# A change to a kernel

A Trainium2 kernel in raw Bass. Each change is traced through the code before it is run; then its result is given, and at the end why.

## The inputs

From the reference program:

~~~python
D_MODEL = 1024
BATCH = 1
SEQ = 256
DEPTH = 2
GRID_W = 64
CTX_LEN = 256
HEAD_DIM = 64
ATTN_SCALE = HEAD_DIM ** -0.5
BLOCK = 128
N_MIX_HEADS = D_MODEL // HEAD_DIM
A_HEADS = N_MIX_HEADS // 2
A_KV_HEADS = A_HEADS // 4
A_WINDOW = 128
B_HEADS = N_MIX_HEADS - A_HEADS
NA_KH_MAX = 8
NA_KW = 16
NA_QCOLS = 16
NA_KCOLS = 32
C_HEADS = D_MODEL // (2 * HEAD_DIM)
C_VDIM = 2 * HEAD_DIM
ROPE_THETA = 10000.0
ROPE_AXIS_DIM = HEAD_DIM // 2
FF_DIM = 256 * math.ceil(8 * D_MODEL / (3 * 256))
N_EXPERTS = 8
TOP_K = 2
EXPERT_FF = 7 * D_MODEL // 2
LN_EPS = 1e-5
N_EVEN = (DEPTH + 1) // 2
N_ODD = DEPTH // 2
DN_ALPHA = (2 * DEPTH) ** 0.25
DN_BETA = (8 * DEPTH) ** -0.25
MASK_VALUE = -1e30
A_Q = A_HEADS * HEAD_DIM
A_KV = A_KV_HEADS * HEAD_DIM
B_W = B_HEADS * HEAD_DIM
AB_SPLITS = [A_Q, A_Q + A_KV, A_Q + 2 * A_KV, A_Q + 2 * A_KV + B_W, A_Q + 2 * A_KV + 2 * B_W]
AB_IN = A_Q + 2 * A_KV + 3 * B_W
AB_OUT = A_Q + B_W
C_QK = C_HEADS * 2 * HEAD_DIM
~~~

The reference program's inputs, by name, type and shape:

~~~text
x: float32 [1, 256, 1024]
c: float32 [1, 1024]
ctx: float32 [1, 256, 1024]
c_ctx: float32 [1024]
w_mod: float32 [2, 1024, 6144]
b_mod: float32 [2, 6144]
ln_g: float32 [2, 2, 1024]
ln_b: float32 [2, 2, 1024]
w_in_ab: float32 [1, 1024, 2304]
w_out_ab: float32 [1, 1024, 1024]
sink_a: float32 [1, 8]
rpb_b: float32 [1, 8, 15, 31]
w_in_c: float32 [1, 1024, 3072]
w_out_c: float32 [1, 1024, 1024]
lam_c: float32 [1, 4, 64]
subln_c: float32 [1, 128]
w_ffn_up: float32 [1, 1024, 5632]
w_ffn_down: float32 [1, 2816, 1024]
w_router: float32 [1, 1024, 8]
w_exp_up: float32 [1, 8, 1024, 7168]
w_exp_down: float32 [1, 8, 3584, 1024]
~~~

## The kernel

This version passes the check below. Parts that the changes do not touch are left out, as marked.

~~~python
import math
from contextlib import ExitStack
import numpy as np
import concourse.bass as bass
from concourse import mybir
F32 = mybir.dt.float32
F32R = mybir.dt.float32r
U32 = mybir.dt.uint32
I32 = mybir.dt.int32
ALU = mybir.AluOpType
ACT = mybir.ActivationFunctionType
AX = mybir.AxisListType
P = 128
D = 1024
KT = D // P
SEQ = 256
CTX = 256
BLK = 4
TOK = BLK * P
DEPTH = 2
# ... lines 21 to 30 left out
FF = 2816
FT = FF // P
DU = 1 + (FT - 2) // 4
# ... lines 34 to 37 left out
ALPHA = (2 * DEPTH) ** 0.25
SCALE = HD ** -0.5
MASK = -1e30 / SCALE
LAM_INIT = 0.8 - 0.6 * math.exp(-0.3)
# ... lines 42 to 48 stand in the diff
DR = 2 * ROWS - 1
DC = 2 * NKW - 1
ZL = 2 * GRID_W - 1
C_ID, C_ROT, C_MA, C_MB, C_COS, C_SIN, C_IOTA, C_ADD = 0, 128, 256, 768, 832, 1088, 1344, 1352
C_ALL = 1354
NS = 3
BIG = 2 * P
SLOTS = BIG + NS * LANE
# ... lines 57 to 116 left out
def trunk(nc, x, ctx_in, vecs, consts, item_consts, w_mod, ln_g, ln_b, w_in_ab, w_out_ab, sink_a, rpb, w_in_c,
          w_out_c, lam_c, subln, w_up, w_down, w_router, w_eup, w_edown, out):
    ctx = ExitStack()
    with ctx:
        base = 16512
        def sb(name, shape, dt, off):
            return nc.alloc_sbuf_tensor_at(name, shape, dt, offset=base + off)
        def sem(name):
            return ctx.enter_context(nc.semaphore(name))
        K = 1024
# ... lines 127 to 133 stand in the diff
        CN = sb("CN", [P, C_ALL], F32, 112 * K)
        o = 112 * K + 5440
        assert 4 * C_ALL <= 5440
        ZERO = sb("ZERO", [P, 512], F32, o); o += 2048
        VT = sb("VT", [P, 160], F32, o); o += 640
        ST = sb("ST", [P, KT, LANE], F32, o); o += 1024
        MODC = sb("MODC", [P, DEPTH, 48, 2], F32, o); o += 768
# ... lines 141 to 143 left out
        SM = sb("SM", [P, 384], F32, o); o += 1536
        IDX = sb("IDX", [P, 2, 8], U32, o); o += 64
        R0 = 125 * K
        assert o <= R0, o
        F = sb("F", [P, KT, TOK], F32, R0)
        ROWS_PRE = sb("ROWS_PRE", [P, 2, 512], F32, R0 + 58 * K)
# ... lines 150 to 156 left out
        S = sb("S", [P, 2, 4, 512], F32, R0 + 58 * K)
        PT = sb("PT", [P, 2, 512], F32, R0 + 74 * K)
        PT0 = sb("PT0", [P, 4, 512], F32, R0 + 74 * K)
        OSB = sb("OSB", [P, D], F32, R0 + 78 * K)
        OSBX = sb("OSBX", [P, D], F32, R0 + 52 * K)
# ... lines 162 to 167 stand in the diff
        T = sb("T", [P, 2, 512], F32, R0 + 60 * K)
        GATE = sb("GATE", [P, 2, D], F32, R0 + 64 * K)
        LNR = sb("LNR", [P, 2, D], F32, R0 + 72 * K)
        TMP = sb("TMP", [P, 512], F32, R0 + 80 * K)
# ... lines 172 to 204 left out
        GS = sb("GS", [P, NS, EFT, LANE], F32, R0 + 40 * K)
# ... lines 206 to 211 left out
        CM = sb("CM", [P, CM_ALL], F32, R0 + 60 * K)
# ... lines 213 to 250 left out
        MODF = SM[:, 352:368].rearrange("p (g k) -> p g k", g=2)
        GW = SM[:, 224:240].rearrange("p (b e) -> p b e", b=2)
        PS = ctx.enter_context(nc.psum_tensor("PS", [P, 8, 512], F32))
# ... lines 254 to 262 stand in the diff
        def move_chunk(w, n0, kh):
            chunks.append(("m", w[kh * 512:(kh + 1) * 512, n0:n0 + 512].rearrange("(k p) n -> p k n", p=P)))
        wi = w_in_ab[0]
        for n0 in (0, 256, 512, 768, 1024, 1280, 1536):
            stat_chunk(wi, n0)
        move_chunk(wi, 1792, 0)
        move_chunk(wi, 1792, 1)
        C_OUT0 = len(chunks)
# ... lines 271 to 273 left out
        C_UP = len(chunks)
        for st in range(FT // 2):
            stat_chunk(w_up[0], st * 256)
            stat_chunk(w_up[0], FF + st * 256)
        C_DN = len(chunks)
# ... lines 279 to 294 left out
        loads = []
        m_next = 0
        for part in (("mod", 0), ("mod", 1), ("mod", 2), ("weight", 0), ("mod", 3), ("weight", 1),
# ... lines 298 to 308 stand in the diff
        pos = {key: i for i, key in enumerate(key for key in loads if key not in early)}
        def mod_block(n):
            return (0, 2, 1, 3)[n] if n < MOD_PRE else n % NB_MOD
        def raw(kind, c):
            if (kind, c) in early:
                return RAWF[:, c, :]
            return RAW[:, pos[kind, c] % RING, :]
        def landed(kind, c):
            if (kind, c) in early:
                return s_early[c], 16
            return s_landed[pos[kind, c] % RING], 16 * (pos[kind, c] // RING + 1)
        def kview(kind, t):
            k = {"s": 8, "m": 4, "h": 2}[kind]
            return t[:, 0:CW // 2 if kind == "h" else CW].rearrange("p (k n) -> p k n", k=k)
# ... lines 323 to 332 left out
        s_modused = sem("mod_chunk_used")
        s_hi = sem("weights_hi_ready")
        s_lo = sem("weights_lo_ready")
        s_khalf = sem("first_contraction_half_used")
        s_fold = sem("norm_rows_folded")
        s_vt = sem("vectors_transposed")
# ... lines 339 to 344 stand in the diff
        s_zp = sem("bias_pad_zeroed")
        s_zpl = sem("bias_pad_landed")
# ... lines 347 to 355 left out
        s_rope = sem("rope_done")
# ... lines 357 to 379 left out
        s_yread = sem("sublayer_out_read")
# ... lines 381 to 445 left out
        s_lam = sem("lambda_exp_input")
        s_lame = sem("lambda_exp_done")
# ... lines 448 to 454 stand in the diff
        def n_keys(l, b):
            return CTX if l == 0 and b < 2 else TOK
        def pts_before(gi):
            return 4 * gi if gi <= NG0 else 4 * NG0 + 2 * (gi - NG0)
# ... lines 459 to 468 left out
        y_read = [0, 8, 16, 20]
# ... lines 470 to 507 left out
        N_ROPE0, N_ROPE = 6, 6 + 16
        def projection(l):
# ... lines 510 to 527 left out
            c0 = 0 if l == 0 else C_IN1
# ... lines 529 to 571 left out
        def _(sp):
            sp.dma_start(VR[:, :], vecs[0:112, :]).then_inc(s_const, 16)
            sp.dma_start(VRN[:, :], vecs[112:160, :]).then_inc(s_const, 16)
            sp.dma_start(CN[:, :], consts).then_inc(s_const, 16)
            for b in range(2):
                sp.dma_start(X[:, b, :], ctx_in[0, b * P:(b + 1) * P, :]).then_inc(s_x, 16)
                sp.dma_start(X[:, 2 + b, :], x[0, b * P:(b + 1) * P, :]).then_inc(s_x, 16)
            def load_mod(m):
                l, nb, kh = m // N_MOD, mod_block(m // 2), m % 2
                sp.dma_start(raw("mod", m), w_mod[l, nb, kh]).then_inc(landed("mod", m)[0], 16)
            order_of = {v: k for k, v in pos.items()}
# ... lines 583 to 589 stand in the diff
                    kind, src = chunks[c]
                    sp.dma_start(kview(kind, raw(what, c)), src).then_inc(landed(what, c)[0], 16)
            sp.wait_ge(s_lo, C_MOE)
            sp.wait_ge(s_tab, 1)
            def load_experts(i, phase):
                e = {}
                for q, (who, what, st, h) in enumerate(order):
# ... lines 597 to 601 left out
                    if q >= MRING or not isinstance(i, int):
                        sp.wait_ge(*chunk_used(q - MRING, i))
# ... lines 604 to 607 left out
                    sp.dma_start(expert_raw(q), src.rearrange("e p n -> p (e n)")).then_inc(s_mland[q % MRING], 16)
# ... lines 609 to 614 left out
            sp.wait_ge(*chunk_used(2 - MRING, last_i + 1))
            sp.dma_start(LNR3[:, 0, :], ln_g[1, 1].partition_broadcast(P)).then_inc(s_lnr3, 16)
            sp.dma_start(LNR3[:, 1, :], ln_b[1, 1].partition_broadcast(P)).then_inc(s_lnr3, 16)
            for n, (b, half) in enumerate(((2, 0), (2, 1), (3, 0), (3, 1))):
                cols = slice(half * 512, (half + 1) * 512)
                sp.wait_ge(s_fin, n + 1)
                sp.dma_start(out[0, (b - 2) * P:(b - 1) * P, cols], X[:, b, cols]).then_inc(s_out, 16)
            sp.wait_ge(s_out, 64)
        @block.gpsimd
        def _(gp):
            gp.memset(ZP[:, :], 0.0).then_inc(s_zp, 1)
            gp.memset(ZERO[:, :], 0.0).then_inc(s_zero, 1)
            gp.memset(ST[:, :, 2:LANE], 0.0).then_inc(s_stz, 1)
# ... lines 628 to 635 left out
            gp.wait_ge(s_modused, 2 * MOD_PRE)
            rows = ZP[:, 0:ZL]
            gp.dma_start(fbias, rows.unsqueeze(1).to_broadcast([B_HEADS * DR, GRID_W, ZL])).then_inc(s_fb, 16)
# ... lines 639 to 659 left out
            for b in (2, 3):
# ... lines 661 to 666 left out
                gp.tensor_tensor(xb, xb, LNR[:, 1, :], ALU.add).then_inc(s_ln, 1)
# ... lines 668 to 671 left out
        def _(pe):
            mm = nc.tensor.matmul
# ... lines 674 to 679 left out
            nc.tensor.transpose(PS[:, 7, 112:160], VRN[:, :], CN[0:48, C_ID:C_ID + 48]).then_inc(s_vt, 1)
            def mod_columns(n, bank):
                pe.wait_ge(s_modrow, n + 1)
                for j in range(4):
                    at = (mod_block(n) * 4 + j) * 2
# ... lines 685 to 690 stand in the diff
                for k in range(4):
                    last = mm(PS[k * LANE:(k + 1) * LANE, bank, :], ST[:, kh * 4 + k, :], w[:, k, :],
                              start=(kh == 0), stop=(kh == 1))
                last.then_inc(s_modused, 1)
# ... lines 695 to 720 left out
            mod_columns(1, 2).then_inc(s_modcol, 1)
            pe.wait_ge(s_lo, 1)
            first_half(0, 0, 0, range(0, 2))
            pe.wait_ge(s_modrow, 1)
# ... lines 725 to 728 left out
            pe.wait_ge(s_modrow, 2)
            mod_half(3, 0, 7)
            mod_half(3, 1, 7)
            pe.wait_ge(s_lo, 2)
            first_half(2, 1, 0, range(0, 4))
            mod_columns(2, 3)
            mod_columns(3, 3).then_inc(s_modcol, 1)
# ... lines 736 to 754 left out
            def h_halves(h):
                for half in range(2):
                    for j in range(2):
                        b = 2 * half + j
                        pe.wait_ge(s_xh, ln_before[h - 1] + b + 1)
                        if j == 0:
                            pe.wait_ge(s_yread, y_read[h - 1] + 4 + 2 * half + 2)
                        for dt in range(KT):
                            bank, at = half_place(half, dt)
# ... lines 764 to 767 left out
            def gates(p):
                l, seg = p // 2, 2 if p % 2 == 0 else 5
                for s, st in ((0, 1), (1, 0)) if l == 0 else ((1, 0),):
                    for half in range(2):
                        for j in range(4):
                            col = MODC[:, l, seg * 8 + half * 4 + j, st:st + 1].to_broadcast([P, P])
                            last = nc.tensor.transpose(PS[:, gate_bank(p, s, half), j * P:(j + 1) * P], col, ident)
                        last.then_inc(s_gps, 1)
            def split_ready(c):
                pe.wait_ge(s_lo, c + 1)
                return c % 2
            def rope(l, i, tiles):
                for n, tt, j in rope_tiles(l, i):
                    pe.wait_ge(s_qdr, tiles)
                    if n >= 2:
                        pe.wait_ge(s_rope, n - 1)
                    mm(PS[:, 6 + n % 2, 0:SEQ], CN[:, C_ROT:C_ROT + P], tt[:, j, CTX:TOK],
                       start=True, stop=True).then_inc(s_rps, 1)
            def project(l):
# ... lines 787 to 806 left out
                def plain(n0):
                    return lambda W, w, k: kview("s", W[:, w, :])[:, k, n0:n0 + P]
                every, lat = slice(0, TOK), slice(CTX, TOK)
                if l == 0:
                    plan = ["q", "q", "a", "q", "q", "k", "k"]
# ... lines 812 to 817 stand in the diff
                        for b in range(BLK):
                            def fill(ps, b=b):
                                for k in range(KT):
                                    tk = slice(b * P, (b + 1) * P)
                                    last = mm3(ps, HH[:, k, tk], HL[:, k, tk], kview("s", WH[:, w, :])[:, k, :],
# ... lines 823 to 829 left out
                    if c > c0:
                        rope(l, c - c0 - 1, drained)
                    drained = t[0]
                    c += 1
                rope(l, c - c0 - 1, drained)
                for nh in range(1 if l == 0 else 2):
# ... lines 836 to 838 left out
                    for kh in range(2):
                        w = split_ready(c)
                        for b in range(BLK):
                            for k in range(4):
                                tk = slice(b * P, (b + 1) * P)
                                last = mm3(PS[:, tile_bank(l, t[0] + b), :], HH[:, kh * 4 + k, tk], HL[:, kh * 4 + k, tk],
                                           kview("m", WH[:, w, :])[:, k, :], kview("m", WL[:, w, :])[:, k, :],
                                           kh == 0 and k == 0, kh == 1 and k == 3)
                            if kh == 1:
# ... lines 848 to 853 stand in the diff
                gs = groups[0]
                pe.wait_ge(s_qdr, NT0)
                pe.wait_ge(s_rope, N_ROPE0)
# ... lines 857 to 887 left out
                    last.then_inc(s_ops, 1)
                scores(0, *gs[0], range(4))
# ... lines 890 to 907 stand in the diff
                    weigh(i, b, g, 1)
            def attention1():
                pe.wait_ge(s_qdr, NT0 + NT1)
                pe.wait_ge(s_rope, N_ROPE)
# ... lines 912 to 930 left out
                def weigh(i):
# ... lines 932 to 934 left out
                    pe.wait_ge(s_otr, NG0)
# ... lines 936 to 942 left out
                def turn_block(q):
                    pe.wait_ge(s_ob, q + 1)
                    pe.wait_ge(s_exp, 4 * (NG0 + NG1))
# ... lines 946 to 958 left out
                        turn_block(0)
                turn_block(1)
# ... lines 961 to 967 stand in the diff
                        pe.wait_ge(s_gate, 4 if l == 0 else 10)
                    for kh in range(2):
# ... lines 970 to 981 left out
            def ffn():
                c = C_UP
                for st in range(FT // 2):
                    if st == 1:
# ... lines 986 to 994 stand in the diff
                                    if k == 0:
                                        pe.wait_ge(s_hf, h_before[1] + KT)
                                last = mm3(PS[:, st % 2 * 4 + gu * 2 + j, :],
                                           kview("s", WH[:, w, :])[:, k, j * P:(j + 1) * P],
# ... lines 999 to 1002 left out
                pe.wait_ge(s_mul, FT - 2)
                for i, (nh, u, nk, k0) in enumerate(units):
                    w = split_ready(c)
# ... lines 1006 to 1012 stand in the diff
                        for k in range(nk):
                            last = mm3(PS[:, y_bank(1, nh, b), :], down_hi(i)[:, k, tk], down_lo(i)[:, k, tk],
                                       kview(kind, WH[:, w, :])[:, k, :], kview(kind, WL[:, w, :])[:, k, :],
                                       u == 0 and k == 0, u == DU - 1 and k == nk - 1)
                        if u == DU - 1:
# ... lines 1018 to 1046 stand in the diff
                for k in (0, 4, 1, 5, 2, 6, 3, 7):
                    if k < 4:
# ... lines 1049 to 1062 left out
                tri, one = CM[:, M_TRI:M_TRI + P], CM[:, M_ONE:M_ONE + P]
# ... lines 1064 to 1072 left out
                mm(PS[:, 2, 8:16], one, MASKS[:, 0, :], start=False, stop=True).then_inc(s_rk, 1)
                pe.wait_ge(s_pr, 1)
                mm(PS[0:NC, 3, 16:24], one[0:NC, 0:NC], CMPR, start=True, stop=True).then_inc(s_nd, 1)
                pe.wait_ge(s_pp, 1)
                mm(PS[0:NC, 3, 24:25], tri[0:NC, 0:NC], PRES, start=True, stop=True).then_inc(s_ix, 1)
# ... lines 1078 to 1080 left out
                mm(PS[0:1, 3, 72:72 + n], CM[0:NC, M_E:M_E + 1], CHOICE, start=True, stop=True).then_inc(s_tb, 1)
# ... lines 1082 to 1325 left out
        def _(act):
            fn = nc.scalar.activation
            done = [0]
            def split(upto):
                for c in range(done[0], min(upto, C_MOE)):
                    act.wait_ge(*landed("weight", c))
                    if c >= 2:
                        act.wait_ge(*used[c - 2])
                    fn(WH[:, c % 2, 0:width(c)], raw("weight", c)[:, 0:width(c)], ACT.Copy).then_inc(s_hi, 1)
                    done[0] = c + 1
            act.wait_ge(s_vtc, 1)
            for s in range(2):
                fn(ST[:, :, s], VT[:, 96 + 8 * s:104 + 8 * s], ACT.Silu).then_inc(s_silu, 1)
            def mod_row_out(n, bank):
                act.wait_ge(s_modused, 2 * n + 2)
                fn(mod_row(n), PS[:, bank, :].rearrange("p (j q) -> p j q", j=4), ACT.Copy)\
                    .then_inc(s_modrow, 1)
# ... lines 1343 to 1346 left out
            def modulate_first(half):
                act.wait_ge(s_xt, KT)
                act.wait_ge(s_modc, half + 1)
# ... lines 1350 to 1361 left out
            mod_row_out(2, 6)
            mod_row_out(3, 7)
# ... lines 1364 to 1370 stand in the diff
                        if h == 3 and s == 1:
                            continue
                        last = fn(F[:, dt, lo:lo + 256], PS[:, dt % 4, lo:lo + 256], ACT.Identity,
                                  bias=MODC[:, l, seg * 8 + dt, s:s + 1],
# ... lines 1375 to 1397 left out
            def attention0():
                gs = groups[0]
# ... lines 1400 to 1419 left out
                for i, (b, g) in enumerate(gs):
                    nk = n_keys(0, b)
                    for j in range(4):
                        n = 4 * i + j
                        act.wait_ge(s_ptp, n + 1)
# ... lines 1425 to 1432 stand in the diff
                            exps(i + 1, gs[i + 1][0], j)
                    block_hi(i)
            def attention1():
                def exps(i):
                    gi = NG0 + i
                    for j in range(4):
                        act.wait_ge(s_nm, NG0 + 4 * i + j + 1)
# ... lines 1440 to 1446 left out
                def squares(i):
                    q, g = i // 4, i % 4
                    act.wait_ge(s_osb, i + 1)
                    for h in range(2):
                        at = 2 * g + h
                        fn(TQ[:, :], osb1(q)[:, at * P:(at + 1) * P], ACT.Square,
                           accum_out=SS(q)[:, at:at + 1]).then_inc(s_sqa, 1)
# ... lines 1454 to 1479 left out
            def gates(p):
                n = (0, 4, 8, 10)[p]
                for s in ((0, 1) if p < 2 else (1,)):
                    for half in range(2):
                        act.wait_ge(s_gps, n + 1)
                        dst = GATE3 if p == 3 else GATE[:, s, :]
                        fn(dst[:, half * 512:(half + 1) * 512], PS[:, gate_bank(p, s, half), :], ACT.Copy)\
                            .then_inc(s_gate, 1)
                        n += 1
            def root_table():
                fn(SM[:, 247:248], CN[:, C_IOTA:C_IOTA + 1], ACT.Sqrt)
# ... lines 1491 to 1497 stand in the diff
                    act.wait_ge(s_rs, 4 * p + b + 1)
                    fn(X[:, b, :], X[:, b, :], ACT.Identity, bias=NMR[:, b:b + 1], scale=RS[:, b:b + 1])\
                        .then_inc(s_xh, 1)
                def modulate(half, dts):
                    for dt in dts:
                        act.wait_ge(s_hps, h_before[h] + half * KT + dt // 2 * 2 + 2)
                        bank, at = half_place(half, dt)
                        fn(F[:, dt, half * CTX:(half + 1) * CTX], PS[:, bank, at:at + CTX], ACT.Identity,
                           bias=MODC[:, l, seg * 8 + dt, 1 - half:2 - half],
                           scale=MODC[:, l, (seg + 1) * 8 + dt, 1 - half:2 - half]).then_inc(s_hf, 1)
# ... lines 1508 to 1521 left out
            def mixer(l):
# ... lines 1523 to 1528 left out
                c0 = C_OUT0 if l == 0 else C_OUT1
# ... lines 1530 to 1536 left out
            def product_hi(i):
                nh, u, nk, k0 = units[i]
                if i >= 2:
                    act.wait_ge(*used[C_DN + i - 2])
                act.wait_ge(s_mul, min(k0 + nk, FT))
                fn(down_hi(i)[:, 0:nk, :], GT[:, k0:k0 + nk, :], ACT.Copy).then_inc(s_gh, 1)
            for st in range(FT // 2):
                cg = C_UP + 2 * st
                split(cg + 2)
                for j in range(2):
# ... lines 1547 to 1549 left out
                    fn(T[:, j, :], PS[:, st % 2 * 4 + j, :], ACT.Silu).then_inc(s_silg, 1)
                    if j == 0:
                        split(cg + 3)
                split(cg + 4)
                if st == 3:
# ... lines 1555 to 1567 stand in the diff
            root_table()
            norm_halves(1)
            mixer(1)
            h_router()
            act.wait_ge(s_lp, 1)
# ... lines 1573 to 1577 left out
            def gathered(i, dt):
                act.wait_ge(s_gat, i * KT + (dt + 1))
                ps = PS[:, 7 if dt % 2 == 0 else 1, 0:SLOTS]
                shift, scale = MODC[:, 1, 24 + dt, 0:1], MODC[:, 1, 32 + dt, 0:1]
                fn(FE[:, dt, :], ps[:, 0:BIG], ACT.Identity, bias=shift, scale=scale)
                fn(FS[:, dt, :], ps[:, BIG:SLOTS], ACT.Identity, bias=shift, scale=scale).then_inc(s_gev, 1)
# ... lines 1584 to 1604 left out
            for kh in range(2):
                for dt in (4 * kh, 4 * kh + 1):
                    act.wait_ge(s_gat, 4 * kh + 2)
                    fn(FE[:, dt, :], PS[:, dt // 2, dt % 2 * BIG:(dt % 2 + 1) * BIG], ACT.Identity,
                       bias=MODC[:, 1, 24 + dt, 0:1], scale=MODC[:, 1, 32 + dt, 0:1]).then_inc(s_gev, 2)
# ... lines 1610 to 1712 left out
        def _(dve):
# ... lines 1714 to 1718 left out
            def link(ins):
                ins.then_inc(chain_sem[0], 1)
                chain[0] += 1
                dve.wait_ge(chain_sem[0], term[0] + chain[0])
            def split(upto):
                for c in range(done[0], min(upto, C_MOE)):
                    dve.wait_ge(s_hi, c + 1)
                    n = width(c)
                    v.tensor_tensor(WL[:, c % 2, 0:n], raw("weight", c)[:, 0:n], WH[:, c % 2, 0:n].bitcast(F32),
                                    ALU.subtract).then_inc(s_lo, 1)
                    done[0] = c + 1
            dve.wait_ge(s_vt, 1)
            v.tensor_copy(VT[:, :], PS[:, 7, 0:160]).then_inc(s_vtc, 1)
            dve.wait_ge(s_vtc, 1)
            for l in range(DEPTH):
                for seg in (1, 4):
# ... lines 1735 to 1748 stand in the diff
                pick = lambda t, s: t.rearrange("p (g a k s) -> p g a k s", g=2, a=2, s=s)[:, :, half, :, :]
                v.tensor_tensor(pick(MODC[:, 0, 0:16, :].rearrange("p n s -> p (n s)"), 2), pick(PS[:, bank, 0:32], 2),
                                pick(VT[:, 0:16], 1).to_broadcast([P, 2, 4, 2]), ALU.add).then_inc(s_modc, 1)
# ... lines 1752 to 1766 left out
            dve.wait_ge(s_modc, 1)
# ... lines 1768 to 1771 left out
            dve.wait_ge(s_modc, 2)
# ... lines 1773 to 1785 left out
            def fold(l, seg, j):
                g, b = (VT[:, 112 + 8 * (2 * j + r):120 + 8 * (2 * j + r)].unsqueeze(2).to_broadcast([P, KT, 2])
                        for r in range(2))
                shift, scale = (MODC[:, l, 8 * (seg + r):8 * (seg + r + 1), :] for r in range(2))
                tmp = SM[:, 368:384].rearrange("p (k s) -> p k s", s=2)
                link(v.tensor_tensor(tmp, scale, b, ALU.mult))
                link(v.tensor_tensor(shift, shift, tmp, ALU.add))
                return v.tensor_tensor(scale, scale, g, ALU.mult)
# ... lines 1794 to 1801 left out
            def spread(p, b):
# ... lines 1803 to 1806 left out
                v.tensor_tensor(xb, xb, LNR[:, 1, :], ALU.add).then_inc(s_ln, 1)
# ... lines 1808 to 1818 left out
            def attention0():
                gs = groups[0]
                n_sink = [0]
                dve.wait_ge(s_zero, 1)
                def front(gi, b, g):
                    nk = n_keys(0, b)
                    two = b >= 2
                    for j in range(4):
# ... lines 1827 to 1831 left out
                        if two:
                            add = CN[:, C_MA + (b - 2) * SEQ:C_MA + (b - 1) * SEQ] if g < 2 else \
# ... lines 1834 to 1881 left out
                link(v.tensor_scalar(LAM, LAM, -LAM_INIT, None, ALU.add))
                for i, (b, g) in enumerate(gs):
                    if i + 1 < len(gs):
# ... lines 1885 to 1899 stand in the diff
                    for j in range(4):
                        dve.wait_ge(s_sc, 4 * gi + j + 1)
# ... lines 1902 to 1917 left out
                def back(i):
                    gi, g = NG0 + i, i % 4
                    dve.wait_ge(s_ops, 2 * NG0 + i + 1)
                    r = RI(gi).rearrange("p (h i) -> p h i", i=2)
                    v.tensor_tensor(osb1(i // 4)[:, g * 256:(g + 1) * 256].rearrange("p (h d) -> p h d", h=2),
                                    PS[:, 4 + i % 2, 0:256].rearrange("p (h d) -> p h d", h=2),
                                    r[:, :, 0:1].to_broadcast([P, 2, P]), ALU.mult).then_inc(s_osb, 1)
                def mean_squares(q):
                    dve.wait_ge(s_sqa, 8 * (q + 1))
                    v.tensor_scalar(SS(q), SS(q), 1.0 / P, EPS, ALU.mult, ALU.add).then_inc(s_ssq, 1)
# ... lines 1928 to 1933 left out
                def block_lo(q):
                    b = 2 + q
                    for half in range(2):
                        dve.wait_ge(s_oth, NG0 + 2 * q + half + 1)
# ... lines 1938 to 1964 left out
            def residual_block(p, nh, b, between=None):
# ... lines 1966 to 1978 left out
                v.scalar_tensor_tensor(X[:, b, half], X[:, b, half], ALPHA, tmp[:, :],
                                       ALU.mult, ALU.add).then_inc(s_yread, 1)
                dve.wait_ge(s_yread, y_read[p] + nh * len(bs) + i + 1)
                link(v.bn_stats(ST6[:, i, nh * 6:nh * 6 + 6], X[:, b, half]))
            def norm_halves(p):
                def variance(b):
                    link(v.bn_aggr(MV[:, b, :], ST6[:, b, :]))
                    v.tensor_scalar(SV[:, b:b + 1], MV[:, b, 1:2], EPS, None, ALU.add).then_inc(s_var, 1)
# ... lines 1987 to 1998 left out
            def norm_router():
                def variance(b):
                    link(v.bn_aggr(MV[:, b, :], ST6[:, b - 2, :]))
                    v.tensor_scalar(SV[:, b:b + 1], MV[:, b, 1:2], EPS, None, ALU.add).then_inc(s_var, 1)
# ... lines 2003 to 2012 left out
                for dt in range(4, KT):
                    dve.wait_ge(s_hps, h_before[3] + 4)
                    v.tensor_scalar(F[:, dt, CTX:TOK].rearrange("p (b q) -> p b q", b=2),
                                    PS[:, 2:4, (dt - 4) * P:(dt - 3) * P], MODF[:, 1, dt:dt + 1], MODF[:, 0, dt:dt + 1],
                                    ALU.mult, ALU.add).then_inc(s_hfv, 1)
# ... lines 2018 to 2023 left out
            def mixer(l):
                for i, (c, _) in enumerate(projection(l)):
# ... lines 2026 to 2028 left out
                    if l == 1 and 2 <= i < 2 + BLK:
# ... lines 2030 to 2035 stand in the diff
                else:
                    attention1()
                c0 = C_OUT0 if l == 0 else C_OUT1
# ... lines 2039 to 2050 left out
            def product_lo(i):
                nh, u, nk, k0 = units[i]
                dve.wait_ge(s_gh, i + 1)
                if i == 1:
                    dve.wait_ge(s_up, 2 * FT)
                v.tensor_tensor(down_lo(i)[:, 0:nk, :], GT[:, k0:k0 + nk, :], down_hi(i)[:, 0:nk, :].bitcast(F32),
                                ALU.subtract).then_inc(s_gl, 1)
# ... lines 2058 to 2063 stand in the diff
                        split(cg + 4)
                    dve.wait_ge(s_silg, 2 * st + j + 1)
                    dve.wait_ge(s_up, 4 * st + 3 + j)
                    v.tensor_tensor(GT[:, 2 * st + j, :], T[:, j, :], PS[:, st % 2 * 4 + 2 + j, :],
                                    ALU.mult).then_inc(s_mul, 1)
                if 1 <= st <= BLK:
                    spread(0, st - 1)
# ... lines 2071 to 2092 stand in the diff
            v.memset(SM[:, 245:246], 0.0).then_inc(s_y, 10)
            v.memset(SM[:, 246:247], 0.0).then_inc(s_sused, SPI)
# ... lines 2095 to 2104 left out
            v.tensor_tensor(MASKS, OH[:, :, 0, :], OH[:, :, 1, :], ALU.add).then_inc(s_rm, 1)
            dve.wait_ge(s_rm, 1)
            parts = lambda m: m.rearrange("p b (e t) -> p b e t", t=PARTS)
            v.tensor_copy(parts(MASKP), MASKS.unsqueeze(3).to_broadcast([P, 2, NE, PARTS])).then_inc(s_rm, 1)
# ... lines 2109 to 2234 left out
            def phases(i):
# ... lines 2236 to 2264 left out
                def small_product(st, j):
                    gs = GS[:, j, 4 * st:4 * st + 4, :]
# ... lines 2267 to 2327 left out
def kernel(**inputs):
# ... lines 2329 to 2342 left out
    for name in INPUTS:
        a = given[name]
        arrays["in_" + name] = a
        args.append(nc.dram_tensor("in_" + name, a.shape, mybir.dt.from_np(a.dtype), kind="ExternalInput").ap())
    args.append(nc.dram_tensor("out_0", (1, SEQ, D), F32, kind="ExternalOutput").ap())
    trunk(nc, *args)
    return run_bass_kernel_spmd(nc, [arrays], core_ids=[0]).results[0]["out_0"]
~~~

## The check

Each version is built for the chip and then run in the instruction-level simulator with its race detector on. The run must end, and the outputs must be finite and agree with the reference within bounds. A version can fail by a data race, a semaphore race, a deadlock, NaN or inf, wrong values, a read of memory that it has not written, or a refusal by the build. The simulator fills memory that was never written with NaN and refuses most reads of bytes that still belong to an earlier tile. The race detector takes semaphore waits and drains, with what follows from them, as order. Queue order serves between TensorE's matmuls and transposes, except in the row-tile case below; on another engine it does not order a compute instruction's write after an earlier compute instruction's read, whatever the distance. It also counts as data races, when nothing orders them, two engines on one PSUM bank and 32-partition quadrant, reads included; two matmuls from different row tiles of one tiling mode into one bank and quadrant; and two Pool instructions in which different Q7 cores both read or both write the same 16 partitions, the cores being counted from each operand's start partition. A wait on an engine's compute instruction covers its earlier compute instructions. Most reads of SBUF or PSUM bytes last written under another tensor's name are refused, padding included.

## Change 1, to the kernel above

~~~diff
--- before.py
+++ after.py
@@ -42,7 +42,7 @@
 CW = 2048
 NB_MOD = 6 * D // 512
 N_MOD = NB_MOD * 2
-MOD_PRE, MOD_ATT, MOD_DOWN = 4, 13, (5, 2)
+MOD_PRE, MOD_IN, MOD_UP, MOD_DN = 4, 6, FT // 2, 3
 LANE = 32
 RING = 4
 MRING = 8
@@ -127,7 +127,6 @@
         X = sb("X", [P, BLK, D], F32, 0)
         HH = sb("HH", [P, KT, TOK], F32R, 16 * K)
         HL = sb("HL", [P, KT, TOK], F32R, 32 * K)
-        ROWS_AT = sb("ROWS_AT", [P, KT, TOK], F32, 32 * K)
         RAW = sb("RAW", [P, RING, CW], F32, 48 * K)
         WH = sb("WH", [P, 2, CW], F32R, 80 * K)
         WL = sb("WL", [P, 2, CW], F32R, 96 * K)
@@ -162,6 +161,8 @@
         VR = sb("VR", [112, P], F32, R0 + 62 * K)
         VRN = sb("VRN", [48, P], F32, R0 + 62 * K + 512)
         ZP = sb("ZP", [B_HEADS * DR, ZL + 1], F32, R0 + 64 * K)
+        MSUM_IN = sb("MSUM_IN", [P, 2, 2, 512], F32, R0 + 66 * K)
+        MSUM_UP = sb("MSUM_UP", [P, 2, 2, 512], F32, R0 + 64 * K)
         GT = sb("GT", [P, FT, TOK], F32, R0)
         GH = sb("GH", [P, 2, 4, TOK], F32R, R0 + 44 * K)
         GL = sb("GL", [P, 2, 4, TOK], F32R, 16 * K)
@@ -254,9 +255,13 @@
         fbias = nc.dram_tensor("bias_rows", [B_HEADS * DR, GRID_W, ZL], F32, kind="Internal").ap()
         ident = CN[:, C_ID:C_ID + P]
         def mod_row(n):
-            if n < MOD_PRE:
-                return ROWS_PRE[:, n % 2, :].rearrange("p (j q) -> p j q", j=4)
-            return ROWS_AT[:, n % 2 * 4:n % 2 * 4 + 4, TOK - P:TOK]
+            return ROWS_PRE[:, n % 2, :].rearrange("p (j q) -> p j q", j=4)
+        def mod_sum(n):
+            if n < MOD_PRE + MOD_IN:
+                return MSUM_IN[:, n % 2, :, :]
+            if n < MOD_PRE + MOD_IN + MOD_UP:
+                return MSUM_UP[:, n % 2, :, :]
+            return T
         chunks = []
         def stat_chunk(w, n0):
             chunks.append(("s", w[:, n0:n0 + 256].rearrange("(k p) n -> p k n", p=P)))
@@ -298,11 +303,16 @@
                      ("mod", 4), ("mod", 5), ("mod", 6), ("mod", 7)):
             loads.append(part)
             m_next += part[0] == "mod"
+        mod_in = {2: (8, 9), 3: (10, 11), 4: (12, 13), 5: (14,), 6: (15, 16), 7: (17,), 8: (18, 19)}
+        mod_down = {0: (42,), 1: (43,), 4: (44,), 5: (45,), 8: (46,), 9: (47,)}
+        mod_after = {i + 1: ms for i, ms in mod_in.items()}
+        mod_after.update({C_UP + 2 * st + 3: (20 + 2 * st, 21 + 2 * st) for st in range(MOD_UP)})
+        mod_after.update({C_DN + i + 2: ms for i, ms in mod_down.items()})
         for c in range(2, C_MOE):
             loads.append(("weight", c))
-            rows_here = {C_OUT0: MOD_ATT, C_DN + DU + 2: 1, C_DN + DU + 3: 1}.get(c, int(C_DN < c <= C_DN + MOD_DOWN[0]))
-            for _ in range(2 * rows_here):
-                loads.append(("mod", m_next))
+            for m in mod_after.get(c, ()):
+                assert m == m_next
+                loads.append(("mod", m))
                 m_next += 1
         assert m_next == DEPTH * N_MOD
         early = [("weight", 0), ("weight", 1)]
@@ -339,6 +349,9 @@
         s_vtc = sem("vectors_copied")
         s_silu = sem("silu_c_ready")
         s_modrow = sem("mod_row_copied")
+        s_macc = sem("mod_products_added")
+        s_madd = sem("mod_chunk_added")
+        s_mblk = sem("mod_block_summed")
         s_modcol = sem("mod_columns_in_psum")
         s_modc = sem("mod_columns_ready")
         s_zero = sem("zero_tile_ready")
@@ -448,7 +461,7 @@
         s_dve = sem("vector_chain")
         groups = [[(b, g) for b in range(4) for g in range(4)], [(b, g) for b in (2, 3) for g in range(4)]]
         NG0 = len(groups[0])
-        assert MOD_ATT <= NG0 - 3 and MOD_PRE + MOD_ATT + sum(MOD_DOWN) == DEPTH * NB_MOD
+        assert MOD_PRE + MOD_IN + MOD_UP + MOD_DN == DEPTH * NB_MOD
         g_base = [0, NG0]
         pt_base = [0, 4 * NG0]
         NPT = 4 * NG0 + 2 * len(groups[1])
@@ -583,7 +596,12 @@
             for what, c in loads:
                 if (what, c) not in early and pos[what, c] >= RING:
                     before, cb = order_of[pos[what, c] - RING]
-                    sp.wait_ge(s_lo if before == "weight" else s_modused, cb + 1)
+                    if before == "weight":
+                        sp.wait_ge(s_lo, cb + 1)
+                    elif cb < 2 * MOD_PRE:
+                        sp.wait_ge(s_modused, cb + 1)
+                    else:
+                        sp.wait_ge(s_madd, cb - 2 * MOD_PRE + 1)
                 if what == "mod":
                     load_mod(c)
                 else:
@@ -685,6 +703,18 @@
                     last = mm(PS[:, bank, at:at + 2], mod_row(n)[:, j, :], CN[:, C_ADD:C_ADD + 2],
                               start=True, stop=True)
                 return last
+            col_batches = [2]
+            def sum_columns(n, bank):
+                pe.wait_ge(s_mblk, n - MOD_PRE + 1)
+                pe.wait_ge(s_modc, col_batches[0])
+                one = CN[:, C_IOTA + 1:C_IOTA + 2]
+                for j in range(4):
+                    at = (mod_block(n) * 4 + j) * 2
+                    for s in range(2):
+                        last = mm(PS[:, bank, at + s:at + s + 1], mod_sum(n)[:, s, j * P:(j + 1) * P], one,
+                                  start=True, stop=True)
+                last.then_inc(s_modcol, 1)
+                col_batches[0] += 1
             def mod_half(n, kh, bank):
                 pe.wait_ge(*landed("mod", 2 * n + kh))
                 w = kview("m", raw("mod", 2 * n + kh))
@@ -812,6 +842,9 @@
                 else:
                     plan = ["q"] * 4 + ["k"] * 4
                 for kind in plan:
+                    if l == 0 and 4 <= c - c0 < 7:
+                        pe.wait_ge(s_rope, N_ROPE0)
+                        sum_columns(MOD_PRE + c - c0 - 4, 6)
                     w = split_ready(c)
                     if kind == "a":
                         tile(TOK, standing(w, plain(0), every))
@@ -848,6 +881,9 @@
                                 last.then_inc(s_qps, 1)
                         if kh == 0:
                             last.then_inc(s_khalf, 1)
+                        if l == 0:
+                            for n in ((7,), (8, 9))[kh]:
+                                sum_columns(n, 6)
                         c += 1
                     t[0] += BLK
             def attention0():
@@ -890,18 +926,9 @@
                 for i, (b, g) in enumerate(gs):
                     if i + 1 < len(gs):
                         scores(i + 1, *gs[i + 1], (0, 1))
-                    if 1 <= i <= MOD_ATT:
-                        if i >= 2:
-                            pe.wait_ge(s_modc, i + 1)
-                        mod_columns(MOD_PRE + i - 1, 6).then_inc(s_modcol, 1)
-                    if i < MOD_ATT:
-                        mod_half(MOD_PRE + i, 0, 7)
-                    if i + 1 < len(gs):
                         scores(i + 1, *gs[i + 1], (2, 3))
                     turn(i, b, g, 0)
                     turn(i, b, g, 1)
-                    if i < MOD_ATT:
-                        mod_half(MOD_PRE + i, 1, 7)
                     turn(i, b, g, 2)
                     turn(i, b, g, 3)
                     weigh(i, b, g, 0)
@@ -961,7 +988,7 @@
             def project_out(l):
                 c = C_OUT0 if l == 0 else C_OUT1
                 pe.wait_ge(s_otr, 16 if l == 0 else 20)
-                pe.wait_ge(s_modc, 2 + MOD_ATT + 2 * l)
+                pe.wait_ge(s_modc, 2 + MOD_IN + (MOD_UP + MOD_DN) * l)
                 gates(2 * l)
                 for nh in range(2):
                     if nh == 1:
@@ -986,9 +1013,12 @@
                         pe.wait_ge(s_hf, h_before[2])
                     if st >= 2:
                         pe.wait_ge(s_mul, 2 * (st - 1))
+                        sum_columns(MOD_PRE + MOD_IN + st - 2, st % 2 * 4 + 3)
                     for gu in range(2):
                         w = split_ready(c)
                         for j in range(2):
+                            if st >= 2 and (gu, j) == (1, 1):
+                                pe.wait_ge(s_modc, col_batches[0])
                             for k in range(KT):
                                 if (st, gu, j) == (0, 0, 0) and k % 2 == 0:
                                     pe.wait_ge(s_hr, KT + KT // 2 + k // 2 + 1)
@@ -1006,7 +1036,7 @@
                     pe.wait_ge(s_gl, i + 1)
                     if i == DU:
                         pe.wait_ge(s_gate, 8)
-                        pe.wait_ge(s_modc, 3 + MOD_ATT)
+                        pe.wait_ge(s_modc, col_batches[0])
                     kind = chunks[c][0]
                     for b in range(BLK):
                         tk = slice(b * P, (b + 1) * P)
@@ -1018,29 +1048,20 @@
                             last.then_inc(s_dn, 1)
                     if u < DU - 1:
                         last.then_inc(s_dn, 1)
-                    if i == 0:
+                    if i == 2:
                         pe.wait_ge(s_mul, FT)
+                        for n in (MOD_UP - 2, MOD_UP - 1):
+                            sum_columns(MOD_PRE + MOD_IN + n, 0)
+                        pe.wait_ge(s_modc, col_batches[0])
                         gates(1)
-                    if 1 <= i <= MOD_DOWN[0]:
-                        n = MOD_PRE + MOD_ATT + i - 1
+                    if i == 4:
                         pe.wait_ge(s_gate, 8)
-                        if i >= 3:
-                            pe.wait_ge(s_modrow, n - 1)
-                        for kh in range(2):
-                            mod_half(n, kh, i % 2)
-                        if i >= 2:
-                            mod_columns(n - 1, 2)
-                        if i == MOD_DOWN[0]:
-                            mod_columns(n, 2).then_inc(s_modcol, 1)
-                    if DU + 2 <= i < DU + 2 + MOD_DOWN[1]:
-                        n = DEPTH * NB_MOD - MOD_DOWN[1] + i - DU - 2
-                        pe.wait_ge(s_yread, y_read[1] + 3)
-                        for kh in range(2):
-                            mod_half(n, kh, 4 + n % 2)
-                    if DU + 3 <= i < DU + 3 + MOD_DOWN[1]:
-                        last = mod_columns(DEPTH * NB_MOD - MOD_DOWN[1] + i - DU - 3, 6)
-                        if i == DU + 2 + MOD_DOWN[1]:
-                            last.then_inc(s_modcol, 1)
+                        sum_columns(21, 2)
+                    if i == 8:
+                        pe.wait_ge(s_yread, y_read[1] + 4)
+                        sum_columns(22, 6)
+                    if i == 11:
+                        sum_columns(23, 6)
                     c += 1
             def router():
                 pe.wait_ge(s_wr, 16)
@@ -1364,7 +1385,6 @@
             modulate_first(1)
             def h_phase(h):
                 l, seg = h // 2, 3 * (h % 2)
-                act.wait_ge(s_modc, 4 + MOD_ATT)
                 for dt in range(KT):
                     act.wait_ge(s_hps, h_before[h] + dt + 1)
                     for s, lo in ((1, 0), (0, CTX)):
@@ -1425,8 +1445,6 @@
                         if i >= 1 and j % 2 == 0:
                             act.wait_ge(s_ops, 2 * (i - 1) + j // 2 + 1)
                         fn(PT0[:, j, 0:nk], PS[:, 2 + n % 2, 0:nk], ACT.Copy).then_inc(s_ptc, 1)
-                        if j == 1 and i < MOD_ATT:
-                            mod_row_out(MOD_PRE + i, 7)
                     if i + 1 < len(gs):
                         sinks(i + 1, gs[i + 1][1])
                         for j in range(4):
@@ -1491,7 +1509,7 @@
             def norm_halves(p):
                 h = p + 1
                 l, seg = h // 2, 3 * (h % 2)
-                act.wait_ge(s_fold, 1)
+                act.wait_ge(s_fold, p + 1)
                 def block(b):
                     act.wait_ge(s_var, 4 * p + b + 1)
                     fn(SQ[:, b:b + 1], SV[:, b:b + 1], ACT.Sqrt).then_inc(s_std, 1)
@@ -1555,13 +1573,8 @@
                     for i in range(2):
                         product_hi(i)
             for i in range(len(units)):
-                if i == 0:
+                if i == 2:
                     gates(1)
-                if 1 <= i <= MOD_DOWN[0]:
-                    mod_row_out(MOD_PRE + MOD_ATT + i - 1, i % 2)
-                if DU + 2 <= i < DU + 2 + MOD_DOWN[1]:
-                    n = DEPTH * NB_MOD - MOD_DOWN[1] + i - DU - 2
-                    mod_row_out(n, 4 + n % 2)
                 split(min(C_DN + i + 3, C_IN1 + 1))
                 if i + 2 < len(units):
                     product_hi(i + 2)
@@ -1735,14 +1748,32 @@
                     at = VT[:, l * 48 + seg * 8:l * 48 + seg * 8 + 8]
                     link(v.tensor_scalar(at, at, 1.0, None, ALU.add))
             mod_batches = [0]
-            def mod_columns(n0, n1, bank):
+            adds = [0]
+            def mod_products(m):
+                n, kh = divmod(m, 2)
+                w = kview("m", raw("mod", m))
+                dve.wait_ge(*landed("mod", m))
+                for k in range(4):
+                    for s in range(2):
+                        acc, by = mod_sum(n)[:, s, :], ST[:, 4 * kh + k, s:s + 1]
+                        if (kh, k) == (0, 0):
+                            ins = v.tensor_scalar(acc, w[:, k, :], by, None, ALU.mult)
+                        else:
+                            dve.wait_ge(s_macc, adds[0] - 1)
+                            ins = v.scalar_tensor_tensor(acc, w[:, k, :], by, acc, ALU.mult, ALU.add)
+                        ins.then_inc(s_macc, 1)
+                        adds[0] += 1
+                dve.wait_ge(s_macc, adds[0])
+                v.memset(SM[:, 248 + kh:249 + kh], 0.0).then_inc(s_madd if kh == 0 else s_mblk, 1)
+                if kh == 1:
+                    v.memset(SM[:, 250:251], 0.0).then_inc(s_madd, 1)
+            def sum_columns(n, bank):
                 mod_batches[0] += 1
                 dve.wait_ge(s_modcol, mod_batches[0])
-                l, nb = divmod(n0, NB_MOD)
-                nb, ne = nb * 4, (nb + n1 - n0) * 4
-                ps = PS[:, bank, nb * 2:ne * 2].rearrange("p (n s) -> p n s", s=2)
-                v.tensor_tensor(MODC[:, l, nb:ne, :], ps, VT[:, l * 48 + nb:l * 48 + ne].unsqueeze(2)
-                                .to_broadcast([P, ne - nb, 2]), ALU.add).then_inc(s_modc, 1)
+                l, nb = n // NB_MOD, n % NB_MOD * 4
+                ps = PS[:, bank, nb * 2:nb * 2 + 8].rearrange("p (n s) -> p n s", s=2)
+                v.tensor_tensor(MODC[:, l, nb:nb + 4, :], ps, VT[:, l * 48 + nb:l * 48 + nb + 4].unsqueeze(2)
+                                .to_broadcast([P, 4, 2]), ALU.add).then_inc(s_modc, 1)
             def first_columns(half, bank):
                 mod_batches[0] += 1
                 dve.wait_ge(s_modcol, mod_batches[0])
@@ -1885,15 +1916,11 @@
                         front(i + 1, *gs[i + 1])
                     if i >= 1:
                         block_lo(i - 1)
-                    if 1 <= i <= MOD_ATT:
-                        n = MOD_PRE + i - 1
-                        mod_columns(n, n + 1, 6)
                     if i + 1 < len(gs):
                         normalise(i + 1)
                 block_lo(NG0 - 1)
-                dve.wait_ge(s_modc, 2 + MOD_ATT)
-                fold(0, 3, 0)
-                fold(1, 0, 1).then_inc(s_fold, 1)
+                dve.wait_ge(s_modc, 2 + MOD_IN)
+                fold(0, 3, 0).then_inc(s_fold, 1)
             def attention1():
                 def front(i):
                     gi = NG0 + i
@@ -2030,6 +2057,16 @@
                         spread(1, i - 2)
                     if l == 0 and i == 5:
                         mask_biases()
+                    if l == 0 and i in (4, 5, 6):
+                        sum_columns(i, 6)
+                    if l == 0 and i == 8:
+                        sum_columns(7, 6)
+                    if l == 0:
+                        for m in mod_in.get(i, ()):
+                            mod_products(m)
+                if l == 0:
+                    sum_columns(8, 6)
+                    sum_columns(9, 6)
                 dve.wait_ge(s_rope, N_ROPE0 if l == 0 else N_ROPE)
                 if l == 0:
                     attention0()
@@ -2058,6 +2095,8 @@
             mixer(0)
             for st in range(FT // 2):
                 cg = C_UP + 2 * st
+                if st >= 2:
+                    sum_columns(MOD_PRE + MOD_IN + st - 2, st % 2 * 4 + 3)
                 split(cg + 3)
                 for j in range(2):
                     if j == 1:
@@ -2071,22 +2110,32 @@
                 if st == 5:
                     dve.wait_ge(s_mul, 2 * st + 2)
                     product_lo(0)
+                if st == 0:
+                    dve.wait_ge(s_yread, y_read[1])
+                for m in range(20 + 2 * st, 22 + 2 * st):
+                    mod_products(m)
             product_lo(1)
             for i in range(len(units)):
                 split(min(C_DN + i + 3, C_IN1 + 1))
                 if i + 2 < len(units):
                     product_lo(i + 2)
-                if i == MOD_DOWN[0] - 1:
-                    n = MOD_PRE + MOD_ATT
-                    mod_columns(n, n + MOD_DOWN[0], 2)
+                if i == 2:
+                    for n in (MOD_UP - 2, MOD_UP - 1):
+                        sum_columns(MOD_PRE + MOD_IN + n, 0)
+                if i == 3:
+                    fold(1, 0, 1).then_inc(s_fold, 1)
+                if i == 4:
+                    sum_columns(21, 2)
                 if i == DU:
                     dve.wait_ge(s_ln, 4)
                     residual(1, 0)
-                if i == DU + 3:
-                    n = DEPTH * NB_MOD
-                    mod_columns(n - MOD_DOWN[1], n, 6)
-                    dve.wait_ge(s_modc, 3 + MOD_ATT)
+                if i == 8:
+                    sum_columns(22, 6)
                     fold_router()
+                if i == 11:
+                    sum_columns(23, 6)
+                for m in mod_down.get(i, ()):
+                    mod_products(m)
             norm_halves(1)
             mixer(1)
             v.memset(SM[:, 244:245], 0.0).then_inc(s_blo, BPI)
~~~

### Trace

1. The hunks, in order.
- Constants: `MOD_PRE, MOD_IN, MOD_UP, MOD_DN = 4, 6, 11, 3`, since FT = 22.
- Buffers: `ROWS_AT` goes. `MSUM_IN` (R0+66K, 8 KiB) and `MSUM_UP` (R0+64K, 8 KiB) come, and `mod_sum` gives `T` from block 21 on.
- Loads: mod chunks 8 to 47 are re-placed by `mod_in`, the UP rule and `mod_down`.
- Semaphores: `s_macc`, `s_madd`, `s_mblk` are added.
- SP: ring release of late mod chunks is by `s_madd`.
- PE: `sum_columns` (fp32 matmuls with N = 1) runs in projection 0 (bank 6), in the FFN (bank `st%2*4+3`) and in the down phase (banks 0, 2, 6). The mod work leaves attention 0, and `gates(1)` moves from i = 0 to i = 2.
- ACT: `gates(1)` moves to i == 2, mod row copies go, and `s_fold` is waited per p.
- DVE: `mod_products` and a per-block `sum_columns` are added. Folds move, and the second comes at i == 3 of the down loop.

2. Block arithmetic. 4 + 6 + 11 + 3 = 24 = DEPTH * NB_MOD. IN holds blocks 4 to 9, UP 10 to 20, DN 21 to 23. `mod_in` covers chunks 8 to 19, UP 20 to 41, `mod_down` 42 to 47. The load assertion `m == m_next` holds in that order.

3. Is the product accumulation ordered on DVE? Operation a waits `s_macc >= a - 1`, so operations 0 to a-2 are complete, and a-2 is the previous one with the same s. The scalar `ST[:, 4*kh+k, s:s+1]` is a legal [P, 1] operand. The closing wait on `adds[0]` precedes `s_mblk`. The chain is ordered, and it also covers earlier DVE reads such as those of T.

4. Are the two sum slots reused safely in IN? Block 6 (i = 4) reuses block 4's slot after `sum_columns(4)` at i = 4. Block 7 starts at i = 5 after sum 5, block 8 at i = 6 after sum 6, and block 9 at i = 8 after sum 7. Each DVE sum waits for `s_modcol`, which the PE raises after reading the slot. Every reuse follows its read.

5. Bank 6 in projection 0. The PE waits `s_rope >= 6` before the first sum, so both rope banks have been read. `pe.wait_ge(s_modc, col_batches[0])` keeps each new write behind DVE's previous read. The DVE code that raises `s_rope` is left out, so its place in the loop cannot be checked here.

6. SP ring around the IN loads. Sample: W5 waits for m9 (`s_madd >= 2`, DVE i = 2), W6 for m11 (4, i = 3), W9 for m15 (8, i = 6). These fit a split that reaches chunk i+1 at trip i. The line holding that split is left out.

7. FFN. At st = 2 the PE waits `s_mul >= 2`, then sums block 10 into bank 3. That needs `s_mblk >= 7`, which DVE gives at the end of st = 0. DVE reads it at the start of st = 2, and the PE waits `s_modc` before (gu, j) = (1, 1) overwrites the bank. At st = 10 block 18 goes the same way. MSUM_UP lies over GATE; at st = 0 DVE first waits `s_yread >= y_read[1]`, which follows the earlier residual's use of it. After st = 10, blocks 4 to 18 have been added: `s_modc` = 2 + 15 = 17. Blocks 19 and 20 are summed in MSUM_UP, not yet in columns.

8. Down phase, moved `gates(1)`. Which chunks has ACT split when it reaches i == 2? At st = 10, `split(cg + 4)` with cg = C_UP + 20 gives C_DN + 2. Trip 0 gives `split(C_DN + 3)` and trip 1 `split(C_DN + 4)`, so `s_hi` = C_DN + 4. The min with C_IN1 + 1 cannot bind here: 12 units precede C_IN1. At trip 2 `gates(1)` stands before `split(C_DN + 5)`. It starts with `act.wait_ge(s_gps, 5)`; `gates(0)` made four increments, so only the PE's `gates(1)` can supply the fifth.

9. What does the PE need for it? At i == 2 it runs `for n in (MOD_UP - 2, MOD_UP - 1): sum_columns(MOD_PRE + MOD_IN + n, 0)`, that is blocks 19 and 20. Block 19 asks `s_modc >= 17`, which is met. Block 20 asks `s_modc >= 18`, so DVE must have added block 19. Then comes `pe.wait_ge(s_modc, col_batches[0])` with 19, and only after it `gates(1)`.

10. Where does DVE add block 19? In its own trip i == 2, but after the head of that trip: `split(min(C_DN + i + 3, C_IN1 + 1))` is `split(C_DN + 5)`. DVE's own count also stood at C_DN + 4 after trip 1, so chunk C_DN + 4 is pending, and `dve.wait_ge(s_hi, c + 1)` asks `s_hi >= C_DN + 5`. Only ACT's `split` raises `s_hi`, and ACT's next one stands behind `gates(1)`. Could DVE have split that chunk earlier? st = 10 ends with `split(cg + 4)` = C_DN + 2, so no.

11. The ring is closed. ACT waits for `s_gps` 5 from the PE. The PE waits for `s_modc` 18 from DVE. DVE waits for `s_hi` C_DN + 5 from ACT. These are in-order streams and no other printed line raises any of the three values. `product_lo(4)`, also ahead of DVE's sums, would block in the same way, since `product_hi(4)` follows `gates(1)`. In the old order `gates(1)` at i = 0 depended only on `s_mul` and columns already done, with no DVE step behind a down-loop ACT split.

12. Remaining places. T as a sum buffer from i = 0: its last reads by the FFN product precede `mod_products(41)`, whose `s_macc` waits cover them. `fold(1, 0, 1)` at i == 3 needs blocks 12 to 15, visible through the PE's `s_modc` wait before block 20's columns. `fold_router` at i == 8 needs blocks up to 21, visible in the same way through block 22. ACT's `s_fold >= p + 1` matches two increments. GATE is rewritten only after the PE's `s_gps`, which follows its reads of MSUM_UP. None of these adds a fault.

13. Weighing. The three-engine wait in the down phase depends on no timing: every schedule that gets there stops there. No race or bad read was found on the printed lines before it. The forecast is a hang at trip 2 of the down loop.

Verdict before the run: it deadlocks (chance of passing: 3 in 100).

### Result

The version deadlocked.

~~~text
DeadlockException: Deadlock detected!
simulate(): machine quiescent with 56 timeline(s) still parked — deadlock:
  core 0 I-13308: parked on SemWait { wait: SyncWait { sync_type: semaphore, id: 164, ant_name: Some("gate_rows_in_psum"), wait_mode: sem_ge_imm, wait_value: Some(5), wait_reg: None }, receive_overhead_ns: 8 }
  core 0 I-16558: parked on SemWait { wait: SyncWait { sync_type: semaphore, id: 120, ant_name: Some("weights_hi_ready"), wait_mode: sem_ge_imm, wait_value: Some(40), wait_reg: None }, receive_overhead_ns: 7 }
[cut]
~~~

## Trying a fix

Step 11 of the trace found this ring: `gate_rows_in_psum` (`s_gps`) at 5 is ACT's wait in `gates(1)`, and `weights_hi_ready` (`s_hi`) at 40 = C_DN + 5 is DVE's; the message is then cut. ACT must split and make `product_hi(4)` before `gates(1)`.

~~~diff
--- before.py
+++ after.py
@@ -1574,9 +1574,9 @@
                         product_hi(i)
             for i in range(len(units)):
-                if i == 2:
-                    gates(1)
                 split(min(C_DN + i + 3, C_IN1 + 1))
                 if i + 2 < len(units):
                     product_hi(i + 2)
+                if i == 2:
+                    gates(1)
             root_table()
             norm_halves(1)
~~~

ACT's chunk C_DN + 4 and `product_hi(4)` need only the PE's unit 2, whose `s_dn` increment precedes the PE's sums. DVE can then pass its split and `product_lo(4)`, add blocks 19 and 20, and release the gates. Trips 4, 8 and 11 have no such ring. No count or space changes. The remaining risk is a race the hang hid, chiefly over T, MSUM_IN or a bank whose other users are left out. Chance of passing: 77 in 100.

The patched version passed the check.

The run confirms that the three-engine ring is gone and that nothing behind it fails the check; the patched version was not run on a chip. The patch cures the fault, and the copies in ACT's `gates(1)` now follow trip 2's split. "must" is too strong: DVE's sums at the head of its trip 2 would also open the ring. "need only the PE's unit 2" omits `act.wait_ge(*landed("weight", c))`; unit 2's `s_dn` increment is printed, but that `used[C_DN + 2]` names it rests on left-out lines.

## Why change 1 failed

The rule comes from the code: each engine runs its stream in order, so a wait cannot be met by an increment that sits behind a wait depending on it.

In the kernel before the change, `gates(1)` also preceded ACT's `split`, but between unit 0 and its `gates(1)` the PE waited only for `s_mul` FT, whose increments need no down-loop split.

A chip would hang too: the Trainium skill (Debugging Trainium Hangs) lists an unsatisfiable set of semaphore waits as a cause. Not run there.

The trace in hindsight. The forecast was right, and steps 8 to 11 decided it. Recounted: 2 + 6 + 9 = 17 before block 19, so PE's waits for 18 and 19 follow.

The unprinted split in step 6 and the unprinted `s_rope` source in step 5 were left open. The failing run parked at the down-loop waits that steps 8 and 10 derive, so it did not hang on those earlier points.

To carry over. When a wait on one engine is moved, or the engine that meets it gains a wait on a third, write down the wait each stream holds at that trip and check that the third engine can reach its increment without anything that stands behind the first engine's wait.
